# A change to a kernel

A Trainium2 kernel in Tile. Each change is traced through the code before it is run; then its result is given, and at the end why.

## The inputs

From the reference program:

~~~python
D_MODEL = 2048
BATCH = 1
SEQ = 256
DEPTH = 1
MLA_HEADS = 16
MLA_Q_RANK = 512
MLA_KV_RANK = 512
MLA_NOPE = 128
MLA_ROPE = 64
MLA_V = 128
MLA_QK_DIM = MLA_NOPE + MLA_ROPE
ROPE_THETA = 10000.0
FOX_HEADS = 16
FOX_HEAD_DIM = 128
FOX_FORGET_BIAS = 2.0
MLA_WIDTH = MLA_HEADS * MLA_V
FOX_WIDTH = FOX_HEADS * FOX_HEAD_DIM
MIX_WIDTH = MLA_WIDTH + FOX_WIDTH
Q_BLOCK = 128
PEER_HEADS = 8
PEER_QUERY_DIM = 256
PEER_HALF = PEER_QUERY_DIM // 2
PEER_N_KEYS = 128
PEER_N_EXPERTS = PEER_N_KEYS * PEER_N_KEYS
PEER_TOPK = 16
PEER_BLOCK = 128
NORM_EPS = 1e-6
IN_SPLIT_SIZES = (MLA_Q_RANK, MLA_KV_RANK, MLA_ROPE,
                  FOX_WIDTH, FOX_WIDTH, FOX_WIDTH, FOX_HEADS,
                  MLA_WIDTH, FOX_WIDTH)
IN_WIDTH = sum(IN_SPLIT_SIZES)
IN_SPLIT_POINTS = tuple(sum(IN_SPLIT_SIZES[:i + 1]) for i in range(len(IN_SPLIT_SIZES) - 1))
DEPTH_2 = 2
CHUNK = 64
LEFT_CHUNKS = 8
BAND = (LEFT_CHUNKS + 1) * CHUNK
MAX_REL = 128
N_MEM = 256
MIX_WIDTH_2 = D_MODEL
def setup_inputs(seed=0):
    out = dict(first_inputs(seed))
    for name, value in second_inputs(seed + 1).items():
        if name != "x":
            out[name + "_2"] = value
    return out
def setup_inputs(seed=0):
    import zlib
    import numpy as np
    out = dict(_drawn_inputs(seed))
    spreads = {}
    factors = {'mix_norm_g': 3.499,
     'b_gate': 6.941,
     'mla_q_latent_g': 7.222,
     'mla_kv_latent_g': 6.316,
     'mla_q_norm_g': 7.723,
     'mla_k_norm_g': 7.638,
     'fox_q_norm_g': 5.064,
     'fox_k_norm_g': 5.705,
     'mem_2': 7.218,
     'a_rel_bias_2': 8.0,
     'b_gate_w_2': 3.529,
     'b_gate_b_2': 8.0,
     'b_norm_g_2': 8.0,
     'w_mem_kv_2': 6.137}
    for name, (base, spread) in spreads.items():
        noise = np.random.default_rng([zlib.crc32(name.encode()), seed]).standard_normal(out[name].shape)
        drawn = base * np.exp(spread * noise) if base else spread * noise
        out[name] = __import__('jax').numpy.asarray(drawn.astype(out[name].dtype))
    for name, factor in factors.items():
        out[name] = (out[name] * factor).astype(out[name].dtype)
    return out
~~~

## The kernel

This version passes the check below. Parts that the changes do not touch are left out, as marked.

~~~python
import numpy as np
import concourse.bacc as _bacc
import concourse.bass as bass
import concourse.tile as tile
from concourse import bass_utils, mybir
from concourse._compat import with_exitstack
F = mybir.dt.float32
R = mybir.dt.float32r
B16 = mybir.dt.bfloat16
I32 = mybir.dt.int32
U32 = mybir.dt.uint32
AF = mybir.ActivationFunctionType
OP = mybir.AluOpType
AX = mybir.AxisListType
P = 128
# ... lines 16 to 22 left out
SLOTS = {"b64": 24, "b512": 6, "k1": 6, "k2": 9, "k4": 21, "k16": 1}
SIZES = {"b64": 64, "b512": 512, "k1": 1024, "k2": 2048, "k4": 4096, "k16": 16384}
RAW_BUFS = 3
SPLIT_BUFS = 3
AHEAD = 2
@with_exitstack
def tile_kernel(ctx, tc, a, o):
# ... lines 30 to 33 left out
    wp = ctx.enter_context(tc.tile_pool(name="wp", bufs=SPLIT_BUFS))
    dp = ctx.enter_context(tc.tile_pool(name="dp", bufs=1, space=bass.MemoryType.DRAM))
    ps = ctx.enter_context(tc.tile_pool(name="ps", bufs=2, space=bass.MemoryType.PSUM))
    V, S, G, PE = nc.vector, nc.scalar, nc.gpsimd, nc.tensor
    uid = [0]
    def new(shape, dt=F, cls=None):
        n = 4 if dt != B16 else 2
        for s in shape[1:]:
            n *= s
        if cls is None:
            cls = next(c for c in SIZES if SIZES[c] >= n)
        uid[0] += 1
        return ar.tile(list(shape), dt, tag=cls, bufs=SLOTS[cls], name=f"{cls}_{uid[0]}")
    def const(shape, name, dt=F):
        return cp.tile(list(shape), dt, tag=name, name=name)
    def psum(tag, shape=(P, 512), dt=F):
        uid[0] += 1
        return ps.tile(list(shape), dt, tag=tag, bufs=4 if tag == "acc" else 2, name=f"{tag}_{uid[0]}")
    def row(ap, n, off=0, parts=P):
        return bass.AP(tensor=ap.tensor, offset=off, ap=[[0, parts], [1, n]])
    def load(dst, src, q=None):
        (q or nc.sync).dma_start(dst, src)
# ... lines 56 to 77 left out
    def later(n, fn):
        def gen():
            for _ in range(n):
                yield
            fn()
        return spawn(gen())
# ... lines 84 to 87 left out
    def parts(i, kt):
        n = 1 if i == 0 else 2 if i == 1 else kt
        return [slice(k, k + n) for k in range(0, kt, n)]
    def load_raw(i):
        if i < len(srcs):
            ap, kt, n = srcs[i]
            t = wp.tile([P, kt, n], F, tag="raw", bufs=RAW_BUFS, name=f"raw{i}")
            for k in parts(i, kt):
                load(t[:, k], ap[:, k])
            raws[i] = t
    def split(i):
        if i < len(srcs):
            _, kt, n = srcs[i]
            r = raws.pop(i)
            hi = wp.tile([P, kt, n], R, tag="whi", bufs=SPLIT_BUFS, name=f"whi{i}")
            lo = wp.tile([P, kt, n], R, tag="wlo", bufs=SPLIT_BUFS, name=f"wlo{i}")
            for k in parts(i, kt):
                S.copy(hi[:, k], r[:, k])
                V.tensor_sub(lo[:, k], r[:, k], hi[:, k].bitcast(F))
            splits[i] = (hi, lo)
# ... lines 108 to 121 left out
    def mm3(out, xh, xl, wh, wl, first, last):
        PE.matmul(out, xh, wh, start=first, stop=False)
        PE.matmul(out, xh, wl, start=False, stop=False)
        PE.matmul(out, xl, wh, start=False, stop=last)
    def sel(x, k):
        return x[k // 4][:, k % 4] if isinstance(x, list) else x[:, k]
    def chunk(src_list, xs, after, before=None, n=512):
        def fn():
# ... lines 130 to 132 left out
            acc = [psum("acc") for _ in range(2)]
            k0, np_ = 0, len(src_list)
            for pi in range(np_):
                kt = src_list[pi][1]
                hi, lo = nxt()
                for k in range(kt):
                    for tt in range(2):
                        tk = slice(tt * P, tt * P + P)
                        mm3(acc[tt][:, :n], sel(xh, k0 + k)[:, tk], sel(xl, k0 + k)[:, tk], hi[:, k], lo[:, k],
# ... lines 142 to 149 left out
    ident = const([P, P], "ident")
    identb = const([P, P], "identb", B16)
    maskb = const([P, P], "maskb", B16)
    nhalf = const([P, 16], "nhalf")
    def rstd(ss, n, inv, eps, scale=None):
        r = new([P, n])
        G.tensor_scalar(r, ss, inv, eps, op0=OP.mult, op1=OP.add)
        G.tensor_tensor(r, r, nhalf[:, :n], op=OP.pow)
        return r
    def transposes(ins, evac):
        for b0 in range(0, len(ins), 2):
            nb = min(2, len(ins) - b0)
            pt = psum("bt", (P, 2, 256))
            for b in range(nb):
                for tt in range(2):
                    PE.transpose(pt[:, b, tt * P:(tt + 1) * P], ins[b0 + b][tt], ident)
            evac(b0, nb, pt[:, :nb])
    def evac_split(hi, lo, gain=None):
        def f(b0, nb, pt):
            if gain is None:
                S.copy(hi[:, b0:b0 + nb], pt)
                V.tensor_sub(lo[:, b0:b0 + nb], pt, hi[:, b0:b0 + nb].bitcast(F))
            else:
                for b in range(nb):
                    g = gain[:, b0 + b:b0 + b + 1]
                    S.activation(hi[:, b0 + b], pt[:, b], AF.Copy, scale=g)
                    V.scalar_tensor_tensor(lo[:, b0 + b], pt[:, b], g, hi[:, b0 + b].bitcast(F),
                                           op0=OP.mult, op1=OP.subtract)
        return f
    def square_sums(dst, src, scale):
        junk = new([P, src.shape[2]], cls="b512" if src.shape[2] <= 128 else "k2")
        for j in range(src.shape[1]):
            S.activation(junk, src[:, j], AF.Square, scale=scale, accum_out=dst[:, j:j + 1])
    def heads4(ap):
        return ap.rearrange("p (h d) -> p h d", h=4)
    def bcast(r, n):
        return r.unsqueeze(2).to_broadcast([P, r.shape[1], n])
    def log_sigmoid(x, n, parts=P):
        t, u, w = (new([parts, n]) for _ in range(3))
        V.tensor_scalar(t, x, -1.0, None, op0=OP.mult)
        V.tensor_tensor(t, t, x, op=OP.min)
# ... lines 191 to 193 left out
        V.tensor_scalar(u, t, 1.0, None, op0=OP.add)
        V.tensor_scalar(w, u, -1.0, None, op0=OP.add)
# ... lines 196 to 202 left out
        V.tensor_scalar(x, x, 0.0, None, op0=OP.min)
        V.tensor_sub(x, x, t)
    def causal_heads(parts, extra, bias, vt, y):
        prob, probT, rs = {}, {}, {}
        def scores(h):
            pp = parts(h)
            sc = psum("bs", (P, 3, P))
            for q1 in range(2):
                out = sc[:, 1:3].rearrange("p a b -> p (a b)") if q1 else sc[:, 0]
                n = 256 if q1 else P
                for i, (qT, kT) in enumerate(pp):
                    PE.matmul(out, qT[:, q1 * P:(q1 + 1) * P], kT[:, :n], start=i == 0,
# ... lines 215 to 218 left out
            if bias is not None:
                src = new([P, 3, P], cls="k2")
                b = bias(h)
                V.tensor_tensor(src[:, 1:3], sc[:, 1:3], b, op=OP.add)
                V.tensor_tensor(src[:, 0], sc[:, 0], b[:, 1], op=OP.add)
            m = new([P, 4])
            pr = new([P, 3, P], cls="k2")
# ... lines 226 to 232 left out
        def trans(h):
            pr = prob.pop(h)
            pt = psum("bt", (P, 3, P))
            for i in range(3):
                PE.transpose(pt[:, i], pr[:, i], ident)
            t = new([P, 3, P], cls="k2")
            V.tensor_copy(t, pt)
            probT[h] = t
        def values(h):
            t, r = probT.pop(h), rs.pop(h)
            py = psum("bs", (P, 2, P))
            PE.matmul(py[:, 0], t[:, 0], vt[:, 0, h], start=True, stop=True)
            PE.matmul(py[:, 1], t[:, 1], vt[:, 0, h], start=True, stop=False)
            PE.matmul(py[:, 1], t[:, 2], vt[:, 1, h], start=False, stop=True)
            for tt in range(2):
                S.activation(y[:, tt, h], py[:, tt], AF.Copy, scale=r[:, tt:tt + 1])
# ... lines 249 to 256 left out
    st = {}
    def start():
        gm = const([P, KT], "g_mix")
        V.memset(nhalf, -0.5)
        st["x"] = ([], [])
        for i in range(4):
            xr = new([P, 4, 256])
            xh, xl = new([P, 4, 256], R), new([P, 4, 256], R)
            for k in parts(i, 4):
                load(xr[:, k], a["xT"][:, 4 * i:4 * i + 4][:, k])
                if i == 0 and k.start == 0:
                    load(gm, a["g_mix"])
# ... lines 269 to 271 left out
            for j in range(4):
                g = gm[:, 4 * i + j:4 * i + j + 1]
                S.activation(xh[:, j], xr[:, j], AF.Copy, scale=g)
                V.scalar_tensor_tensor(xl[:, j], xr[:, j], g, xh[:, j].bitcast(F), op0=OP.mult, op1=OP.subtract)
# ... lines 276 to 280 left out
    def start2():
        q = nc.gpsimd
        xt = new([P, 2, D], cls="k16")
        st["xt0"] = xt
        for tt in range(2):
            load(xt[:, tt], a["x"][:, tt])
        for nm, shape in (("g_lat", [P, 8]), ("g_heads", [P, 8])):
            st[nm] = const(shape, nm)
            load(st[nm], a[nm], q)
        load(ident, a["c_ident"], q)
        tmp = new([P, 192])
        st["pos"], st["freq"] = new([P, 2], I32), tmp[:, 160:192]
        load(st["pos"], a["positions"], q)
        load(st["freq"], row(a["c_freq"], 32), q)
        for i, nm in enumerate(("q", "k")):
            st["g_rope_" + nm] = tmp[:, 64 * i:64 * i + 64]
            load(st["g_rope_" + nm], row(a["g_rope_" + nm], 64), q)
        st["b_forget"] = const([P, 16], "b_forget")
        load(st["b_forget"], row(a["b_forget"], 16), q)
        st["causal"] = new([P, P])
        load(st["causal"], a["c_causal"], q)
        st["tri"], st["ones"] = const([P, P], "tri"), const([P, P], "ones")
        load(st["tri"], a["c_tri"], q)
        spawn(start2_gen())
    def start2_gen():
        xt = st["xt0"]
        rx = const([P, 2], "rx")
        st["rx"] = rx
        ss, part = new([P, 2]), new([P, 2, 4])
        for tt in range(2):
            square_sums(part[:, tt], heads4(xt[:, tt]), 1.0)
            yield
        V.tensor_reduce(ss, part, axis=AX.X, op=OP.add)
        r = rstd(ss, 2, 1.0 / D, EPS)
        G.tensor_copy(rx, r)
        V.memset(st["ones"], 1.0)
        V.tensor_copy(identb, ident)
        V.tensor_copy(maskb, st.pop("causal"))
        gk = st["g_heads"]
        st["gq_mla"], st["gq_fox"] = const([P, 1], "gq_mla"), const([P, 1], "gq_fox")
        for nm, i, d in (("gq_mla", 0, 192.0), ("gq_fox", 2, 128.0)):
            V.tensor_mul(st[nm], gk[:, i:i + 1], gk[:, i + 1:i + 2])
            V.tensor_scalar(st[nm], st[nm], d ** -0.5, None, op0=OP.mult)
    def rope_tables():
        spawn(rope_tables_gen())
    def rope_tables_gen():
# ... lines 327 to 329 left out
        for tt in range(2):
            V.tensor_scalar(ang[:, tt], fr, pf[:, tt:tt + 1], None, op0=OP.mult)
        yield
        magic = 12582912.0
        V.tensor_scalar(k, ang, 0.5 / PI, magic, op0=OP.mult, op1=OP.add)
        V.tensor_scalar(k, k, magic, None, op0=OP.subtract)
        rest = 2 * PI
        for bits in (7, 11, 15, None):
            c = rest if bits is None else np.floor(rest * 2.0 ** bits) / 2.0 ** bits
            rest -= c
            V.scalar_tensor_tensor(ang, k, -float(c), ang, op0=OP.mult, op1=OP.add)
# ... lines 341 to 344 left out
        S.activation(t, ang, AF.Sin, scale=0.5)
        yield
        V.tensor_mul(cs, t, t)
        V.tensor_scalar(cs, cs, -2.0, 1.0, op0=OP.mult, op1=OP.add)
        for nm, scale in (("q", 192.0 ** -0.5), ("k", 1.0)):
            g = st["g_rope_" + nm]
            tb = const([P, 2, 4, 32], "rope_" + nm)
            for tt in range(2):
                for i, (half, tr) in enumerate(((0, cs), (1, sn), (0, sn), (1, cs))):
                    V.scalar_tensor_tensor(tb[:, tt, i], g[:, half * 32:half * 32 + 32], scale, tr[:, tt],
                                           op0=OP.mult, op1=OP.mult)
            st["rope_" + nm] = tb
    def rope(dst, src, tb, tt, nh):
        def t(i):
            return tb[:, tt, i].unsqueeze(1).to_broadcast([P, nh, 32])
        x1, x2, o1, o2 = src[:, :, 0:32], src[:, :, 32:64], dst[:, :, 0:32], dst[:, :, 32:64]
        t1 = new([P, nh, 32])
        t2 = new([P, nh, 32])
        G.tensor_tensor(t1, x1, t(0), op=OP.mult)
        G.tensor_tensor(t2, x2, t(1), op=OP.mult)
        G.tensor_tensor(o1, t1, t2, op=OP.subtract)
        t1 = new([P, nh, 32])
        t2 = new([P, nh, 32])
        G.tensor_tensor(t1, x1, t(2), op=OP.mult)
        G.tensor_tensor(t2, x2, t(3), op=OP.mult)
        G.tensor_tensor(o2, t1, t2, op=OP.add)
    def latent_cols(which, c0, c1):
        def after(acc):
# ... lines 373 to 375 left out
            for tt in range(2):
                S.activation(tok[:, tt, c0:c1], acc[tt][:, 0:c1 - c0], AF.Copy, scale=st["rx"][:, tt:tt + 1])
            if c1 < 512:
                return
            if "lat" not in st:
                st["lat"] = new([P, 2, 2, 4, 256], R, cls="k16")
            hi, lo = (st["lat"][:, which == "ckv", i] for i in range(2))
            st[which] = (hi, lo)
            def gen():
# ... lines 385 to 389 left out
                for tt in range(2):
                    V.tensor_scalar(tok[:, tt], tok[:, tt], r[:, tt:tt + 1], None, op0=OP.mult)
                yield
                g = st["g_lat"][:, 0:4] if which == "cq" else st["g_lat"][:, 4:8]
                transposes([[tok[:, tt, b * P:(b + 1) * P] for tt in range(2)] for b in range(4)],
                           evac_split(hi, lo, g))
            spawn(gen())
        return after
    def kv_after(acc):
        latent_cols("ckv", 296, 512)(acc)
        kpe_after([t[:, 216:296] for t in acc])
    def kpe_after(acc):
        kp = const([P, 2, 1, 64], "kpe")
        kr = const([P, 2, 1, 64], "kpe_rot")
        ssk = const([P, 2], "kpe_ss")
        lf = new([P, 2, 16])
        bf = st["b_forget"]
        for tt in range(2):
# ... lines 408 to 415 stand in the diff
                square_sums(ssk[:, tt:tt + 1], kp[:, tt], 1.0)
# ... lines 417 to 427 stand in the diff
        later(2, lambda: load(yd[i], y.rearrange("p a h d -> p a (h d)")))
    def norm_heads(acc, ss0, inv, key, gain, extra_scale=None, rope_src=None):
        outT = new([P, 4, 256])
        st[key] = outT
        ropeT = None
        if rope_src is not None:
            ropeT = new([P, 2, 256])
            st[key + "_r"] = ropeT
        tok = new([P, 2, 4, P])
        for tt in range(2):
            f = tok[:, tt].rearrange("p h d -> p (h d)")
            if extra_scale is None:
                S.copy(f, acc[tt])
            else:
                S.activation(f, acc[tt], AF.Copy, scale=extra_scale[:, tt:tt + 1])
        def gen():
# ... lines 444 to 446 left out
            if ss0 is not None:
                for tt in range(2):
                    G.tensor_tensor(ss[:, tt * 4:tt * 4 + 4], ss[:, tt * 4:tt * 4 + 4], ss0(tt), op=OP.add)
            r = rstd(ss, 8, inv, EPS)
            yield
            for tt in range(2):
                V.tensor_tensor(tok[:, tt], tok[:, tt], bcast(r[:, tt * 4:tt * 4 + 4], P), op=OP.mult)
            if rope_src is not None:
                rt = new([P, 2, 4, 64])
                for tt in range(2):
                    G.tensor_tensor(rt[:, tt], rope_src(tt), bcast(r[:, tt * 4:tt * 4 + 4], 64), op=OP.mult)
            yield
            def ev(b0, nb, pt):
                if gain is None:
                    S.copy(outT[:, b0:b0 + nb], pt)
                else:
                    S.activation(outT[:, b0:b0 + nb], pt, AF.Copy, scale=gain)
# ... lines 464 to 470 left out
    def att_runner():
        while True:
# ... lines 473 to 475 left out
            for _ in att_queue.pop(0):
                yield
    def fox(g):
        def q_after(acc):
            st["fq_task"] = norm_heads(acc, None, 1.0 / P, ("fqT", g)[0] + str(g), st["gq_fox"], st["rx"])
        def k_after(acc):
            st["fk_task"] = norm_heads(acc, None, 1.0 / P, "fkT" + str(g), None, st["rx"])
        def v_after(acc):
            vt = new([P, 2, 4, P])
            for tt in range(2):
                S.activation(vt[:, tt].rearrange("p h d -> p (h d)"), acc[tt], AF.Copy, scale=st["rx"][:, tt:tt + 1])
            def gen():
                qT, kT = st.pop("fqT" + str(g)), st.pop("fkT" + str(g))
                for t in (st["fq_task"], st["fk_task"]):
                    while not t.done:
# ... lines 491 to 497 stand in the diff
            fq, fk = st["fq_task"], st["fk_task"]
            def wait():
                while not (fq.done and fk.done):
                    yield
                yield from gen()
            return spawn(wait())
        return q_after, k_after, v_after
    def q_rope_after(j):
        def after(acc):
            raw = new([P, 2, 8, 64])
            rot = new([P, 2, 8, 64])
            sq = new([P, 2, 8])
            st["qrot", j], st["qss", j] = rot, sq
            for tt in range(2):
                S.copy(raw[:, tt].rearrange("p h d -> p (h d)"), acc[tt])
            def gen():
                for tt in range(2):
                    t = new([P, 8, 64])
                    G.tensor_tensor(t, raw[:, tt], raw[:, tt], op=OP.mult)
                    V.tensor_reduce(sq[:, tt], t, axis=AX.X, op=OP.add)
                    rope(rot[:, tt], raw[:, tt], st["rope_q"], tt, 8)
# ... lines 519 to 521 left out
    def mla(g):
# ... lines 523 to 527 left out
        def k_after(acc):
            st["mk", g] = norm_heads(acc, lambda tt: st["ssk"][:, tt:tt + 1].to_broadcast([P, 4]), 1.0 / 192,
                                     "mkT%d" % g, None, None,
                                     lambda tt: st["kr"][:, tt].to_broadcast([P, 4, 64]))
        def v_after(acc):
            vt = new([P, 2, 4, P])
            for tt in range(2):
                S.copy(vt[:, tt].rearrange("p h d -> p (h d)"), acc[tt])
            qT, qr, kT, kr = (st.pop(n % g) for n in ("mqT%d", "mqT%d_r", "mkT%d", "mkT%d_r"))
            tq, tk = st["mq", g], st["mk", g]
            def gen():
# ... lines 539 to 541 left out
                def parts(h):
                    pr = slice(64 * (h % 2), 64 * (h % 2) + 64)
                    return [(qT[:, h], kT[:, h]), (qr[pr, h // 2], kr[pr, h // 2])]
                def extra(h, out, diag, n):
                    PE.matmul(diag, identb, maskb, start=False, stop=True)
# ... lines 547 to 569 left out
    def gate(c):
        def before():
            bg = new([P, 512])
            load(bg, row(a["b_gate"], 512, off=512 * c))
            y = new([P, 2, 512])
            load(y, yd[c])
            st["gin", c] = (bg, y)
        def after(acc):
            bg, y = st.pop(("gin", c))
            hi, lo = new([P, 4, 256], R), new([P, 4, 256], R)
            st["mT", c] = (hi, lo)
            z = new([P, 2, 512])
            for tt in range(2):
                V.scalar_tensor_tensor(z[:, tt], acc[tt], st["rx"][:, tt:tt + 1], bg, op0=OP.mult, op1=OP.add)
            def gen():
                S.activation(z, z, AF.Sigmoid)
                G.tensor_tensor(z, z, y, op=OP.mult)
                yield
                yield
                transposes([[z[:, tt, b * P:(b + 1) * P] for tt in range(2)] for b in range(4)],
                           evac_split(hi, lo))
            st["mT_task", c] = spawn(gen())
        chunk(pieces(w1[13 + c]), xs, after, before=before)
    def wout(kg, first=False, last=False):
        for n in range(4):
            def fn(n=n):
                if first and n == 0:
                    xa = new([P, 2, D], cls="k16")
                    load(xa, a["x"])
                    st["xa"] = xa
                acc = [psum("acc") for _ in range(2)]
                for j in range(2):
# ... lines 602 to 604 left out
                    hi, lo = nxt()
                    for k in range(4):
                        for tt in range(2):
                            tk = slice(tt * P, tt * P + P)
                            mm3(acc[tt], mh[:, k, tk], ml[:, k, tk], hi[:, k], lo[:, k],
                                j == 0 and k == 0, j == 1 and k == 3)
                    if j == 1:
                        xa = st["xa"]
                        for tt in range(2):
                            xc = xa[:, tt, n * 512:(n + 1) * 512]
                            V.tensor_tensor(xc, acc[tt], xc, op=OP.add)
                        if last:
# ... lines 617 to 619 left out
    def x_ready(n):
        if n == 0:
            st["x_ss"] = new([P, 2, 4])
            st["h2"] = ([], [])
            gf = const([P, KT], "g_ffn")
            load(gf, a["g_ffn"])
            st["g_ffn"] = gf
        xa, hi, lo = st["xa"], new([P, 4, 256], R), new([P, 4, 256], R)
        st["h2"][0].append(hi)
        st["h2"][1].append(lo)
        def gen():
# ... lines 631 to 634 left out
            transposes([[xa[:, tt, (4 * n + b) * P:(4 * n + b + 1) * P] for tt in range(2)] for b in range(4)],
                       evac_split(hi, lo, st["g_ffn"][:, 4 * n:4 * n + 4]))
            if n == 3:
                ss = new([P, 2])
                V.tensor_reduce(ss, st["x_ss"], axis=AX.X, op=OP.add)
                r = rstd(ss, 2, 1.0 / D, EPS)
                rh = const([P, 2], "rh")
                G.tensor_copy(rh, r)
                st["rh"] = rh
                load(xd, xa)
# ... lines 645 to 664 left out
    wout(1, last=True)
    gd = dp.tile([8, P, P, 32], F, name="gd")
    ad = dp.tile([32, P, 1024], F, name="ad")
    xd = dp.tile([P, 2, D], F, name="xd")
    slot = {}
    def peer_start():
        sk = [new([P, 8, P]) for _ in range(2)]
        for i in range(2):
            load(sk[i], a["sub_keys"][:, 8 * i:8 * i + 8])
        io = const([P, P], "iota")
        load(io, row(a["c_iota"], P))
        st["sk"], st["iota"] = sk, io
        for nm in ("s", "i"):
            slot[nm] = new([P, 2, KT, 16], cls="k2")
        t = new([P, 3, 2, P])
        for i, nm in enumerate(("i1", "i2", "gt")):
            slot[nm] = t[:, i]
    def peer_q(c):
        def after(acc):
            tok = new([P, 2, 512])
            for tt in range(2):
                S.activation(tok[:, tt], acc[tt], AF.Copy, scale=st["rh"][:, tt:tt + 1])
            qT = new([P, 4, 256])
            def gen():
                yield
                transposes([[tok[:, tt, b * P:(b + 1) * P] for tt in range(2)] for b in range(4)],
                           lambda b0, nb, pt: S.copy(qT[:, b0:b0 + nb], pt))
                yield
                scs = []
                for tt in range(2):
                    p4 = psum("bs", (P, 4, P))
                    for b in range(4):
                        PE.matmul(p4[:, b], qT[:, b, tt * P:(tt + 1) * P], st["sk"][c // 2][:, 4 * (c % 2) + b],
                                  start=True, stop=True)
                    sc = new([P, 4, P])
                    S.copy(sc, p4)
# ... lines 701 to 718 left out
    def route():
# ... lines 720 to 723 left out
        sT = {"i1": t[:, 0], "i2": t[:, 1]}
        ghT, glT = new([P, 256], R), t[:, 2]
        for tt in range(2):
            s, ix = slot["s"][:, tt], slot["i"][:, tt]
            ts, tp = new([P, 8, 16]), new([P, 8, 16])
            for h in range(8):
                cand = new([P, 16, 16])
                V.tensor_tensor(cand, s[:, 2 * h].unsqueeze(2).to_broadcast([P, 16, 16]),
                                s[:, 2 * h + 1].unsqueeze(1).to_broadcast([P, 16, 16]), op=OP.add)
                top16(ts[:, h], tp[:, h], cand.rearrange("p a b -> p (a b)"), 256)
                yield
            hi, lo = new([P, 8, 16]), new([P, 8, 16])
            V.tensor_scalar(hi, tp, 1.0 / 16, -0.46875, op0=OP.mult, op1=OP.add)
            V.tensor_scalar(hi, hi, 12582912.0, None, op0=OP.add)
            V.tensor_scalar(hi, hi, 12582912.0, None, op0=OP.subtract)
            V.scalar_tensor_tensor(lo, hi, -16.0, tp, op0=OP.mult, op1=OP.add)
            i16 = st["iota"][:, :16]
            for which, sel, nm in ((0, hi, "i1"), (1, lo, "i2")):
                for h0 in range(0, 8, 2):
                    eq = new([P, 2, 16, 16], cls="k2")
                    V.tensor_tensor(eq, sel[:, h0:h0 + 2].unsqueeze(3).to_broadcast([P, 2, 16, 16]),
                                    i16.unsqueeze(1).unsqueeze(1).to_broadcast([P, 2, 16, 16]), op=OP.is_equal)
                    src = ix.rearrange("p (h c) k -> p h c k", c=2)[:, h0:h0 + 2, which]
                    G.tensor_tensor(eq, eq, src.unsqueeze(2).to_broadcast([P, 2, 16, 16]), op=OP.mult)
                    V.tensor_reduce(slot[nm][:, tt, 16 * h0:16 * h0 + 32].rearrange("p (h k) -> p h k", h=2), eq,
                                    axis=AX.X, op=OP.add)
                    yield
            nm8, sm = new([P, 8]), new([P, 8])
            V.tensor_scalar(nm8, ts[:, :, 0], -1.0, None, op0=OP.mult)
            V.tensor_tensor(ts, ts, nm8.unsqueeze(2).to_broadcast([P, 8, 16]), op=OP.add)
            S.activation(ts, ts, AF.Exp)
            V.tensor_reduce(sm, ts, axis=AX.X, op=OP.add)
            V.reciprocal(sm, sm)
            V.tensor_tensor(slot["gt"][:, tt].rearrange("p (h k) -> p h k", h=8), ts,
                            sm.unsqueeze(2).to_broadcast([P, 8, 16]), op=OP.mult)
            yield
            pt = psum("bt", (P, 3, P))
            for i, nm in enumerate(("i1", "i2", "gt")):
                PE.transpose(pt[:, i], slot[nm][:, tt], ident)
            tk = slice(tt * P, tt * P + P)
            V.tensor_copy(sT["i1"][:, tk], pt[:, 0])
            V.tensor_copy(sT["i2"][:, tk], pt[:, 1])
            S.copy(ghT[:, tk], pt[:, 2])
            V.tensor_sub(glT[:, tk], pt[:, 2], ghT[:, tk].bitcast(F))
            yield
            for tb in range(4 * tt, 4 * tt + 4):
                stage = new([P, P, 32])
                ohs = None
# ... lines 772 to 793 stand in the diff
                yield
    def expert_u(c):
        def after(acc):
            tok = new([P, 2, 512])
            for tt in range(2):
                V.tensor_scalar(tok[:, tt], acc[tt], st["rh"][:, tt:tt + 1], None, op0=OP.mult)
            aT = new([P, 4, 256])
            def gen():
                yield
                transposes([[tok[:, tt, b * P:(b + 1) * P] for tt in range(2)] for b in range(4)],
                           lambda b0, nb, pt: S.activation(aT[:, b0:b0 + nb], pt, AF.Gelu))
                yield
                yield
                load(ad[c], aT.rearrange("p a b -> p (a b)"))
            st["u", c] = spawn(gen())
        def before():
            if c == 30:
                st["route"].finish()
                later(2, lambda: (gate_in(0), gate_in(1)))
# ... lines 813 to 816 left out
    def gate_in(c):
        at, gt = new([P, 4, 256]), new([P, 8, 4, 32])
        load(at.rearrange("p a b -> p (a b)"), ad[c])
        load(gt.rearrange("p b i t -> p b (i t)"),
             gd[:, :, 4 * c:4 * c + 4].rearrange("b p i t -> p b (i t)"))
        st["vin", c] = (at, gt)
    def gate_mul(c):
        at, gt = st.pop(("vin", c))
        hi, lo = new([P, 4, 256], R), new([P, 4, 256], R)
        V.tensor_tensor(at.rearrange("p i (b t) -> p i b t", b=8), at.rearrange("p i (b t) -> p i b t", b=8),
                        gt.rearrange("p b i t -> p i b t"), op=OP.mult)
        S.copy(hi, at)
        V.tensor_sub(lo, at, hi.bitcast(F))
        st["w", c] = (hi, lo)
    def expert_v(c0, last):
        for n in range(4):
            def fn(n=n):
                if n == 0 and c0 == 0:
                    st["xa"] = new([P, 2, D], cls="k16")
                    load(st["xa"], xd)
                if n == 0 and not last:
                    gate_in(c0 + 2)
                    gate_in(c0 + 3)
                if n in (2, 3) and not last:
                    gate_mul(c0 + n)
                acc = [psum("acc") for _ in range(2)]
                for j in range(2):
                    wh, wl = st["w", c0 + j]
                    hi, lo = nxt()
                    for k in range(4):
                        for tt in range(2):
# ... lines 848 to 860 stand in the diff
                    tick()
            job([(a["peer_v"][c0 + j, n], 4, 512) for j in range(2)], fn)
    def mem_tile(j):
        if j == 0:
            st["mem"] = ([], [])
# ... lines 866 to 875 stand in the diff
        xa, hi, lo = st["xa"], new([P, 4, 256], R), new([P, 4, 256], R)
        st["x2"][0].append(hi)
        st["x2"][1].append(lo)
        def gen():
            yield
            transposes([[xa[:, tt, (4 * n + b) * P:(4 * n + b + 1) * P] for tt in range(2)] for b in range(4)],
                       evac_split(hi, lo))
            yield
        return spawn(gen())
    def to_heads(key, scale):
        def after(acc):
            tok = new([P, 2, 512])
            outT = new([P, 4, 256])
            st[key] = outT
            for tt in range(2):
                S.activation(tok[:, tt], acc[tt], AF.Copy, scale=scale)
# ... lines 892 to 897 left out
    def to_tokens(key):
        def after(acc):
            vt = new([P, 2, 4, P])
            st[key] = vt
            for tt in range(2):
                S.copy(vt[:, tt].rearrange("p h d -> p (h d)"), acc[tt])
# ... lines 904 to 907 left out
    def gate_logits(l):
        def after(acc):
            tok = new([P, 2, 16])
            for tt in range(2):
                S.copy(tok[:, tt], acc[tt])
            lg = new([P, 2, 256])
            st["lg"] = lg
            gw, gb = new([16, 256]), new([P, 256])
            load(gw, a["gate_w"][l])
            load(gb, row(a["gate_b"], 256, off=256 * l))
            def gen():
                yield
                pt = psum("bt", (16, 2, P))
                for tt in range(2):
                    PE.transpose(pt[:, tt], tok[:, tt], ident)
                lrT = new([16, 2, P])
                V.tensor_copy(lrT, pt)
                yield
                pl = psum("bs", (P, 2, 256))
                for tt in range(2):
                    PE.matmul(pl[:, tt], lrT[:, tt], gw, start=True, stop=True)
                V.tensor_tensor(lg, pl, gb.unsqueeze(1).to_broadcast([P, 2, 256]), op=OP.add)
                f = lg.rearrange("p a b -> p (a b)")
                yield from log_sigmoid(f, 512)
                V.tensor_scalar(f, f, 1.0 / 16, None, op0=OP.mult)
            st["lg_task"] = spawn(gen())
        return after
    def gla(l):
        qkT, vt, lg = st["bqk"], st["bv"], st["lg"]
# ... lines 937 to 953 stand in the diff
                kx = new([P, P])
                for tt in range(2):
                    tk = slice(tt * P, tt * P + P)
                    q, k = qkT[:, hp, tk], qkT[:, 2 + hp, tk]
                    lgh = lg[:, tt, hp * P:hp * P + P]
                    for i in range(2):
                        pe = psum("bs", (P, 4, P))
                        if i == 0 or tt == 0:
                            PE.matmul(pe, lgh, Nm[:, 4 * i:4 * i + 4], start=True, stop=True)
                        else:
                            PE.matmul(pe[:, 0:3], lgh, Nm[:, 4:7], start=True, stop=True)
                            PE.matmul(pe[:, 3], lgh, Nx, start=True, stop=True)
                        S.activation(f[:, 4 * i:4 * i + 4], pe, AF.Exp)
                    V.tensor_tensor(qf, f, q.unsqueeze(1).to_broadcast([P, 8, P]), op=OP.mult)
                    V.tensor_tensor(f, f, k.unsqueeze(1).to_broadcast([P, 8, P]), op=OP.mult)
                    if tt == 0:
                        G.tensor_copy(kx, f[:, 7])
                    yield
                    for e in range(2):
                        pr, h = slice(64 * e, 64 * e + 64), 2 * hp + e
                        prod, at = new([P, 8, P]), new([P, P])
                        for i in range(2):
                            pa = psum("bs", (P, 4, P))
                            for s in range(4):
                                if 4 * i + s < 7:
                                    PE.matmul(pa[:, s], f[pr, 4 * i + s], qf[pr, 4 * i + s], start=True, stop=True)
                                else:
                                    PE.matmul(pa[:, s], k[pr], q[pr], start=True, stop=True)
                            V.tensor_tensor(prod[:, 4 * i:4 * i + 4], pa, msk[:, 4 * i:4 * i + 4], op=OP.mult)
                        V.tensor_reduce(at, prod.rearrange("p l i -> p i l"), axis=AX.X, op=OP.add)
                        if tt:
                            px = psum("bt", (P, P))
                            PE.matmul(px, kx[pr], qf[pr, 7], start=True, stop=True)
                            ax = new([P, P])
                            S.copy(ax, px)
                        yield
                        po = psum("bs", (P, P))
                        if tt:
                            PE.matmul(po, ax, vt[:, 0, h], start=True, stop=False)
                        PE.matmul(po, at, vt[:, tt, h], start=not tt, stop=True)
                        S.copy(y[:, tt, h], po)
                        S.activation(at, po, AF.Square, accum_out=ss[:, tt, h:h + 1])
            r = rstd(ss.rearrange("p a b -> p (a b)"), 8, 1.0 / P, EPS)
            for tt in range(2):
                V.tensor_tensor(y[:, tt], y[:, tt], bcast(r[:, 4 * tt:4 * tt + 4], P), op=OP.mult)
                G.tensor_tensor(y[:, tt], y[:, tt], gg.unsqueeze(1).to_broadcast([P, 4, P]), op=OP.mult)
        st["y_task", 2] = spawn(gen())
    def band(l, g):
        qT, kT, vt = st["aq"], st["ak"], st["av"]
# ... lines 1003 to 1013 stand in the diff
        qT, kT, vt = st["mq"], st["memk"], st["memv"]
        tq, tk = st["mq_task"], st["memk_task"]
        y = new([P, 2, 4, P])
        st["y", 3] = y
        def gen():
            while not (tq.done and tk.done):
                yield
            pend = {}
            for s in range(6):
                if s >= 2:
                    h = s - 2
                    pT, r = pend.pop(("t", h))
                    py = psum("bs", (P, 2, P))
                    for tt in range(2):
                        for m in range(2):
                            PE.matmul(py[:, tt], pT[:, 2 * tt + m], vt[:, m, h], start=m == 0, stop=m == 1)
                    for tt in range(2):
                        S.activation(y[:, tt, h], py[:, tt], AF.Copy, scale=r[:, tt:tt + 1])
                if 1 <= s <= 4:
                    h = s - 1
                    pr, r = pend.pop(("p", h))
                    pt = psum("bt", (P, 4, P))
                    for i in range(4):
                        PE.transpose(pt[:, i], pr[:, i // 2, (i % 2) * P:(i % 2) * P + P], ident)
# ... lines 1038 to 1040 left out
                if s < 4:
                    h = s
                    sc = psum("bs", (P, 2, 256))
                    for tt in range(2):
                        PE.matmul(sc[:, tt], qT[:, h, tt * P:tt * P + P], kT[:, h], start=True, stop=True)
# ... lines 1046 to 1054 left out
    def z_gate(i):
        def after(acc):
# ... lines 1057 to 1061 left out
            hi, lo = new([P, 4, 256], R), new([P, 4, 256], R)
            st["yT"][0].append(hi)
            st["yT"][1].append(lo)
            for tt in range(2):
                S.activation(z[:, tt], acc[tt], AF.Silu)
            G.tensor_tensor(z, z, y.rearrange("p a h d -> p a (h d)"), op=OP.mult)
            def gen():
                yield
                transposes([[z[:, tt, b * P:(b + 1) * P] for tt in range(2)] for b in range(4)], evac_split(hi, lo))
            st["yT_task", i] = spawn(gen())
        return after
    def out2(l):
        def rows(n):
            gb = new([P, 2, 512])
            load(gb[:, 0], row(a["ln_g"], 512, off=D * l + 512 * n))
            load(gb[:, 1], row(a["ln_b"], 512, off=D * l + 512 * n))
            st["gb", n] = gb
        def gen():
            xa, mv = st["xa"], st["stats"]
            ag, nb = new([P, 2, 2]), new([P, 2])
            for tt in range(2):
                V.bn_aggr(ag[:, tt], mv[:, tt])
            r = rstd(ag[:, :, 1], 2, 1.0, LN_EPS)
            V.scalar_tensor_tensor(nb, ag[:, :, 0], -1.0, r, op0=OP.mult, op1=OP.mult)
            for n in range(4):
                gb = st.pop(("gb", n))
                for tt in range(2):
# ... lines 1089 to 1095 stand in the diff
                    yield
                    x2_ready(n)
            if l == 0:
                yield
                load(xd, xa)
        for n in range(4):
            def fn(n=n):
                if n == 0:
                    st["stats"] = new([P, 2, 4, 6])
                if n == 2:
                    for i in range(4):
                        rows(i)
                yh, yl = st["yT"]
                acc = [psum("acc") for _ in range(2)]
                for pi in range(4):
                    if n == 0:
                        st["yT_task", pi].finish()
                    hi, lo = nxt()
                    for k in range(4):
                        for tt in range(2):
                            tk = slice(tt * P, tt * P + P)
                            mm3(acc[tt], yh[pi][:, k, tk], yl[pi][:, k, tk], hi[:, k], lo[:, k],
                                pi == 0 and k == 0, pi == 3 and k == 3)
                    if pi == 3:
                        xa = st["xa"]
                        for tt in range(2):
                            xc = xa[:, tt, n * 512:(n + 1) * 512]
                            V.scalar_tensor_tensor(xc, xc, ALPHA, acc[tt], op0=OP.mult, op1=OP.add)
                            V.bn_stats(st["stats"][:, tt, n], xc)
                        if n == 3:
                            st["ln_task"] = spawn(gen())
                    if n == 1 and l == 0:
                        mem_tile(pi)
                    tick()
            job(pieces(a["w_out_2"][l, n]), fn)
    def layer(l):
# ... lines 1132 to 1139 left out
        def to_pairs(acc, b, scale):
            tok, outT = new([P, 2, 256]), st["bqk"]
            for tt in range(2):
                S.activation(tok[:, tt], acc[tt][:, 0:256], AF.Copy, scale=scale)
# ... lines 1144 to 1159 left out
        def reload():
            st["xa"] = new([P, 2, D], cls="k16")
            load(st["xa"], xd)
# ... lines 1163 to 1186 left out
def prep(inp):
# ... lines 1188 to 1235 left out
    d["gate_w"], d["gate_b"], d["b_norm_g"] = ca(f("b_gate_w_2")), ca(f("b_gate_b_2")), ca(f("b_norm_g_2"))
# ... lines 1237 to 1241 left out
    d["a_bias"] = ca(np.stack([far, near], 3).transpose(0, 2, 1, 3, 4))
    lev = np.zeros((128, 8, 128), np.float32)
    msk = np.zeros((128, 8, 128), np.float32)
    for s, h in enumerate((64, 32, 16, 8, 4, 2, 1)):
# ... lines 1246 to 1248 left out
        msk[:, s] = (t // (2 * h) == u // (2 * h)) & ((t // h < u // h) if h == 64 else (t // h != u // h))
    lev[:, 7] = ii[:, None] > ii[None, :]
    msk[:, 7] = ii[:, None] == ii[None, :]
    d["c_levels"], d["c_masks"] = lev, msk
    d["c_cross"] = (ii[:, None] <= ii[None, :]).astype(np.float32)
# ... lines 1254 to 1259 left out
def kernel(**inputs):
# ... lines 1261 to 1264 left out
    out = nc.dram_tensor("out_0_dram", (P, 2, D), F, kind="ExternalOutput").ap()
# ... lines 1266 to 1271 left out
~~~

## The check

Each version is built for the chip and then run in the instruction-level simulator with its race detector on. The run must end, and the outputs must be finite and agree with the reference within bounds. A version can fail by a data race, a semaphore race, a deadlock, NaN or inf, wrong values, a read of memory that it has not written, or a refusal by the build. The simulator fills memory that was never written with NaN and refuses most reads of bytes that still belong to an earlier tile. Tile gives a tile its slot at its first write; tiles of one tag take their slots in the order in which the code first writes them, while other ready work may be reordered; a deadlock over slots is found when the kernel is built. The race detector takes semaphore waits and drains, with what follows from them, as order. Queue order serves between TensorE's matmuls and transposes, except in the row-tile case below; on another engine it does not order a compute instruction's write after an earlier compute instruction's read, whatever the distance. It also counts as data races, when nothing orders them, two engines on one PSUM bank and 32-partition quadrant, reads included; two matmuls from different row tiles of one tiling mode into one bank and quadrant; and two Pool instructions in which different Q7 cores both read or both write the same 16 partitions, the cores being counted from each operand's start partition. A wait on an engine's compute instruction covers its earlier compute instructions. Most reads of SBUF or PSUM bytes last written under another tensor's name are refused, padding included.

## Change 1, to the kernel above

~~~diff
--- before.py
+++ after.py
@@ -408,8 +408,8 @@
             r = st["rx"][:, tt:tt + 1]
             V.tensor_scalar(kp[:, tt, 0], acc[tt][:, 0:64], r, None, op0=OP.mult)
             V.scalar_tensor_tensor(lf[:, tt], acc[tt][:, 64:80], r, bf, op0=OP.mult, op1=OP.add)
-        cum = const([16, 256], "cum")
-        st["kr"], st["ssk"], st["cum"] = kr, ssk, cum
+        cum, cumb, pick = const([80, 256], "cum"), const([80, 256], "cumb", B16), const([80, 16], "pick", B16)
+        st["kr"], st["ssk"], st["cum"], st["pick"] = kr, ssk, cumb, pick
         def gen():
             yield
             for tt in range(2):
@@ -417,11 +417,24 @@
                 rope(kr[:, tt], kp[:, tt], st["rope_k"], tt, 1)
             yield from log_sigmoid(lf.rearrange("p a b -> p (a b)"), 32)
             yield
-            pc = psum("bs", (16, 2, P))
-            PE.matmul(pc[:, 0], lf[:, 0], st["tri"], start=True, stop=True)
-            PE.matmul(pc[:, 1], lf[:, 0], st["ones"], start=True, stop=False)
-            PE.matmul(pc[:, 1], lf[:, 1], st["tri"], start=False, stop=True)
-            S.activation(cum, pc.rearrange("p a b -> p (a b)"), AF.Copy, scale=-1.0)
+            rep3 = new([P, 2, 80])
+            V.memset(rep3, 0.0)
+            for i in range(3):
+                V.tensor_scalar(rep3[:, :, 32 * i:32 * i + 16], lf, -1.0, None, op0=OP.mult)
+            yield
+            pc = psum("bs", (80, 2, P))
+            PE.matmul(pc[:, 0], rep3[:, 0], st["tri"], start=True, stop=True)
+            PE.matmul(pc[:, 1], rep3[:, 0], st["ones"], start=True, stop=False)
+            PE.matmul(pc[:, 1], rep3[:, 1], st["tri"], start=False, stop=True)
+            S.copy(cum, pc.rearrange("p a b -> p (a b)"))
+            V.memset(pick, 0.0)
+            yield
+            for i in range(3):
+                r = slice(32 * i, 80)
+                V.tensor_copy(cumb[r], cum[r])
+                if i < 2:
+                    V.tensor_sub(cum[r], cum[r], cumb[r])
+                V.tensor_copy(pick[32 * i:32 * i + 16], ident[32 * i:32 * i + 16, 32 * i:32 * i + 16])
         spawn(gen())
     yd = dp.tile([8, P, 2, 512], F, name="yd")
     def store_y(i, y):
@@ -491,7 +504,7 @@
                         yield
                 y = new([P, 2, 4, P])
                 def extra(h, out, diag, n):
-                    PE.matmul(out, ident[:16, 4 * g + h:4 * g + h + 1].to_broadcast([16, P]), st["cum"][:, :n], start=False, stop=False)
+                    PE.matmul(out, st["pick"][:, 4 * g + h:4 * g + h + 1].to_broadcast([80, P]), st["cum"][:, :n], start=False, stop=False)
                     PE.matmul(diag, identb, maskb, start=False, stop=True)
                 yield from causal_heads(lambda h: [(qT[:, h], kT[:, h])], extra, None, vt, y)
                 store_y(4 + g, y)
@@ -772,22 +785,23 @@
                 for t0 in list(range(32 * tb, 32 * tb + 32, 4)) + [None]:
                     prev, ohs = ohs, None
                     if t0 is not None:
-                        ohs = (t0, *(new([P, 4, P], R) for _ in range(3)))
+                        ohs = (t0, *new([P, 4, P], R), new([P, 2, 2, P], R), new([P, 2, 2, P], R))
                         io = st["iota"]
                         for j in range(4):
                             t = t0 + j
                             G.tensor_scalar(ohs[1][:, j], io, sT["i1"][:, t:t + 1], None, op0=OP.is_equal)
-                            for dst, g in ((ohs[2], ghT.bitcast(F)), (ohs[3], glT)):
-                                V.tensor_scalar(dst[:, j], io, sT["i2"][:, t:t + 1], g[:, t:t + 1],
+                            for i, g in enumerate((ghT.bitcast(F), glT)):
+                                V.tensor_scalar(ohs[2 + j // 2][:, j % 2, i], io, sT["i2"][:, t:t + 1], g[:, t:t + 1],
                                                 op0=OP.is_equal, op1=OP.mult)
                     if prev is not None:
-                        p0, oh, rh, rl = prev
-                        pg = psum("bs", (P, 4, P))
-                        for j in range(4):
-                            PE.matmul(pg[:, j], oh[:, j], rh[:, j], start=True, stop=False)
-                            PE.matmul(pg[:, j], oh[:, j], rl[:, j], start=False, stop=True)
-                        q = p0 - 32 * tb
-                        S.copy(stage[:, :, q:q + 4], pg.rearrange("p j i -> p i j"))
+                        for i in range(2):
+                            pg = psum("bs", (P, 2, 2, P))
+                            for j in range(2):
+                                PE.matmul(pg[:, j], prev[1][:, 2 * i + j], prev[2 + i][:, j], start=True, stop=True)
+                            q = prev[0] - 32 * tb + 2 * i
+                            dst = stage[:, :, q:q + 2]
+                            S.copy(dst, pg[:, :, 0].rearrange("p j i -> p i j"))
+                            V.tensor_tensor(dst, pg[:, :, 1].rearrange("p j i -> p i j"), dst, op=OP.add)
                     if t0 is not None:
                         yield
                 later(0, lambda tb=tb, stage=stage: load(gd[tb], stage))
@@ -848,13 +862,14 @@
                             tk = slice(tt * P, tt * P + P)
                             mm3(acc[tt], wh[:, k, tk], wl[:, k, tk], hi[:, k], lo[:, k],
                                 j == 0 and k == 0, j == 1 and k == 3)
+                    if last and n < 2:
+                        mem_tile(2 * n + j)
                     if j == 1:
                         xa = st["xa"]
                         for tt in range(2):
                             xc = xa[:, tt, n * 512:(n + 1) * 512]
                             V.tensor_tensor(xc, acc[tt], xc, op=OP.add)
                         if last:
-                            mem_tile(n)
                             x2_ready(n)
                             if n == 3:
                                 load(xd, xa)
@@ -866,10 +881,12 @@
         raw = new([P, 4, 256])
         load(raw, a["memT"][:, 4 * j:4 * j + 4])
         hi, lo = new([P, 4, 256], R), new([P, 4, 256], R)
-        S.copy(hi, raw)
-        G.tensor_tensor(lo, raw, hi.bitcast(F), op=OP.subtract)
         st["mem"][0].append(hi)
         st["mem"][1].append(lo)
+        def make():
+            S.copy(hi, raw)
+            G.tensor_tensor(lo, raw, hi.bitcast(F), op=OP.subtract)
+        later(2, make)
     def x2_ready(n, plain=True):
         if n == 0:
             st["x2"] = ([], [])
@@ -937,17 +954,17 @@
         tq, tl = st["bqk_task"], st["lg_task"]
         y = new([P, 2, 4, P])
         st["y", 2] = y
+        ws = new([P, 4, 8, P], cls="k16")
+        Nm, msk, f, qf = (ws[:, i] for i in range(4))
+        Nx = new([P, P])
+        load(Nm, a["c_levels"])
+        load(msk, a["c_masks"])
+        load(Nx, a["c_cross"])
+        gg = new([P, P])
+        load(gg, row(a["b_norm_g"], P, off=P * l))
         def gen():
             while not (tq.done and tl.done):
                 yield
-            ws = new([P, 4, 8, P], cls="k16")
-            Nm, msk, f, qf = (ws[:, i] for i in range(4))
-            Nx = new([P, P])
-            load(Nm, a["c_levels"])
-            load(msk, a["c_masks"])
-            load(Nx, a["c_cross"])
-            gg = new([P, P])
-            load(gg, row(a["b_norm_g"], P, off=P * l))
             ss = new([P, 2, 4])
             yield
             for hp in range(2):
@@ -1003,11 +1020,11 @@
         tq, tk = st["aq_task"], st["ak_task"]
         y = new([P, 2, 4, P])
         st["y", g] = y
+        bs = new([P, 4, 2, P])
+        load(bs, a["a_bias"][l, :, 4 * g:4 * g + 4])
         def gen():
             while not (tq.done and tk.done):
                 yield
-            bs = new([P, 4, 2, P])
-            load(bs, a["a_bias"][l, :, 4 * g:4 * g + 4])
             yield from causal_heads(lambda h: [(qT[:, h], kT[:, h])], None, lambda h: bs[:, h], vt, y)
         st["y_task", g] = spawn(gen())
     def memory(l):
@@ -1089,7 +1106,7 @@
                     xc = xa[:, tt, n * 512:(n + 1) * 512]
                     S.activation(xc, xc, AF.Identity, scale=r[:, tt:tt + 1], bias=nb[:, tt:tt + 1])
                     V.tensor_tensor(xc, xc, gb[:, 0], op=OP.mult)
-                    V.tensor_tensor(xc, xc, gb[:, 1], op=OP.add)
+                    (G if l == 1 and tt else V).tensor_tensor(xc, xc, gb[:, 1], op=OP.add)
                     if l == 1:
                         load(o[:, tt, n * 512:(n + 1) * 512], xc)
                 if l == 0:
~~~

### Trace

1. The hunks in order.
- kpe_after consts: `cum` grows from [16,256] to [80,256] fp32. `cumb` [80,256] and `pick` [80,16], both bf16, are new, and `st["cum"]` now names `cumb`.
- kpe_after gen: adds `rep3` [P,2,80] (640 bytes, tag k1), a `pc` of 80 partitions in tag bs, and a three-step bf16 split on partitions 0:80, 32:80 and 64:80.
- fox `extra`: lhsT is now a `pick` column and the contraction has 80 rows.
- route: the one-hot tuple `ohs`, its writers, the matmuls, and the evacuation (S copy, then V add).
- expert_v and mem_tile: `mem_tile(2 * n + j)` for n < 2, with the copies delayed by `later(2, make)`.
- gla and band: `ws`, `Nx`, `gg` and `bs` are allocated and loaded before the generator.
- out2: one add goes to G for l == 1, tt == 1.

2. kpe_after, `rep3`. `V.memset(rep3, 0.0)` covers 2 × 80 columns. The three `tensor_scalar` calls write columns 0:16, 32:48 and 64:80 from `lf` [P,2,16], with matching shapes. Columns 16:32 and 48:64 remain zero. The matmul takes lhsT [128,80] and rhs [128,128] into 80 partitions. `pc` has 256 fp32 columns, 1024 bytes, half a bank. The second `start=True` comes after `pc[:, 0]` is complete; it clears bits and leaves data alone. The group in `pc[:, 1]` then accumulates its two products in order. All bytes read by `S.copy(cum, ...)` are written.

3. The split. At i=0 `cumb[0:80]` takes bf16 of `cum`, and `cum` becomes the residue. At i=1 rows 32:80 take bf16 of the residue and subtract again. At i=2 rows 64:80 take the third piece. Rows 0:16, 32:48 and 64:80 therefore hold pieces one, two and three, about 24 bits together. Are the values selected right? `pick[32*i:32*i+16]` receives `ident[32*i:32*i+16, 32*i:32*i+16]`, a 16×16 identity. For head c, column c has a one in rows c, 32+c and 64+c, so the product is the sum of the three pieces. The old scale of -1.0 is now in `rep3`. The arithmetic holds.

4. Operand rules in the split. `V.tensor_sub(cum[r], cum[r], cumb[r])` has both SBUF inputs starting at the same partition, so the different-quadrant hang described in the Trainium skill's VectorE page does not arise. The range 32:80 starts at partition 32 and spans 48 partitions, crossing a quadrant edge. Is such a span legal for one instruction? The Trainium skill does not say what span a start at 32 allows. This stays open as a second risk of a build refusal.

5. fox `extra`. lhsT is `pick[:, 4g+h]` broadcast to [80,128], with rhs `cumb[:, :n]`; both are bf16. The output is fp32 PSUM inside an open group, start=False, so it adds. The names match their writers: `pick` and `cumb` are written by the kpe generator, a few yields after kv_after. The order of jobs before the first fox head lies in left-out lines and cannot be confirmed here.

6. route, the tuple. The old line was `ohs = (t0, *(new([P, 4, P], R) for _ in range(3)))`: the star unpacked a generator of three tiles, giving four entries. The new line is `ohs = (t0, *new([P, 4, P], R), new([P, 2, 2, P], R), new([P, 2, 2, P], R))`. What does the star bind to here? In Python it binds to the single call `new([P, 4, P], R)`, and that call returns `ar.tile(...)`, one tile rather than a list or a generator. The other two calls are plain entries. The star therefore iterates over the [128,4,128] tile itself.

7. Two outcomes by hand at tt=0, tb=0, t0=0.
 a. The tile object is not iterable: the tuple expression raises at once and no kernel is built.
 b. It iterates by indexing its leading dimension: `ohs[1]` is then row 0, with the partition dimension dropped or cut to one partition, `ohs[2]` is row 1, `ohs[3]` is row 2, and the two [P,2,2,P] tiles sit at the tail.
 For (b), j=0: `ohs[1][:, 0]` is no [128,128] slice, while `io` is [128,128], so the output of `G.tensor_scalar` has the wrong shape. Then `ohs[2 + j // 2][:, j % 2, i]` indexes a row cut out of a three-dimensional tile; a row of rank two cannot take three indices. The build fails under (b) too.
 Could a printed line turn `new` into something returning a sequence? `return ar.tile(list(shape), dt, tag=cls, bufs=SLOTS[cls], name=...)` is its only return, and other callers slice the result directly. Nothing closes the question. This is the finding.

8. The rest of route, had the tuple been right. `[P,2,2,P]` is 2048 bytes, class k2, as before. One matmul streams `prev[2+i][:, j]` as 256 columns into `pg[:, j]`; two of them fill the 2 KiB bank, the second `start=True` finding the first complete. `S.copy(dst, ...)` reads hi, then V adds lo from the same bank. The order between them comes from `dst` and the same PSUM tile, which Tile tracks. V has one PSUM input and one SBUF input, which is legal. That design computes hi + lo, as before.

9. expert_v. The calls are n=0, j=0,1 giving 0,1 and n=1, j=0,1 giving 2,3: the same four tiles. `make` runs at the third tick after the call, so the last copies fall in n=2, before the block ends. `raw` is read after its load, and hi/lo are written in `make` before a later layer can read them.

10. gla and band. Tag k16 has one slot, and the first write of `ws` is now `load(Nm, ...)` at call time. If a reader of the old `xa` were traced after it, the build could find a slot cycle. The calls that place gla against x2_ready and reload are in left-out lines, so no fault is claimed. `bs` is 4096 bytes in k4, with 21 slots, loaded somewhat earlier.

11. out2. `G.tensor_tensor(xc, xc, gb[:, 1])` has only SBUF operands; the following store of `xc` depends on it and Tile gives the wait.

12. Weighing. The starred tile in route is met while the kernel is traced, before anything simulates, and it fails on every reading of step 7. The 48-partition range from partition 32 is a further possible refusal, in the same class. The slot order of `ws` is only possible, and is also found no earlier than the build. The forecast is that the build does not produce a kernel.

Verdict before the run: the build refuses it (chance of passing: 3 in 100).

### Result

The version was refused by the build.

~~~text
AssertionError: TensorCopy input 0 (cum_660) accesses 48 partitions starting at partition 32; an SBUF/PSUM operand of a non-DMA instruction must start at partition 0 (up to 128 partitions), 64 (up to 64) or 32 or 96 (up to 32)
  line 146, in fn: tick()
  line 75, in tick: t.step()
  line 63, in step: next(self.gen)
  line 434, in gen: V.tensor_copy(cumb[r], cum[r])
~~~

## Trying a fix

Step 4 left this risk open. `cum_660` is the [80,256] tile `cum`. At i = 1, `r = slice(32 * i, 80)` is 32:80, so `V.tensor_copy(cumb[r], cum[r])` reads 80 - 32 = 48 partitions from 32, where at most 32 may be taken. The added `r` line set it off; 0:80 at i = 0 and 64:80 at i = 2 are allowed. A repair must keep both pieces of work at i = 1 in legal spans: 32:64 and 64:80, for the copy and the subtraction alike. This keeps the three-piece split. The build stopped before `route`, where the star of `*new([P, 4, P], R)` unpacks a single tile, as step 6 says; it is dropped too.

~~~diff
--- before.py
+++ after.py
@@ -431,8 +431,8 @@
             yield
             for i in range(3):
-                r = slice(32 * i, 80)
-                V.tensor_copy(cumb[r], cum[r])
-                if i < 2:
-                    V.tensor_sub(cum[r], cum[r], cumb[r])
+                for r in ((slice(0, 80),), (slice(32, 64), slice(64, 80)), (slice(64, 80),))[i]:
+                    V.tensor_copy(cumb[r], cum[r])
+                    if i < 2:
+                        V.tensor_sub(cum[r], cum[r], cumb[r])
                 V.tensor_copy(pick[32 * i:32 * i + 16], ident[32 * i:32 * i + 16, 32 * i:32 * i + 16])
         spawn(gen())
@@ -786,5 +786,5 @@
                     prev, ohs = ohs, None
                     if t0 is not None:
-                        ohs = (t0, *new([P, 4, P], R), new([P, 2, 2, P], R), new([P, 2, 2, P], R))
+                        ohs = (t0, new([P, 4, P], R), new([P, 2, 2, P], R), new([P, 2, 2, P], R))
                         io = st["iota"]
                         for j in range(4):
~~~

All spans become 0:80, 32:64 and 64:80, each within the stated limits, and rows 64:80 still pass through both subtractions before the third copy. The tuple has its four entries, so the later indexing fits. No tile is added. What remains is hidden behind the refusal: the earlier claim of the single k16 slot by `ws`, whose order rests on left-out lines, and the delayed copies of `mem_tile`. These keep the chance well below certain. Chance of passing: 77 in 100.

The patched version was refused by the build.

~~~text
ValueError: Not enough space for pool "wp" with 72 kb per partition, max_allocated=0 in MemoryType.SB. There was 71.84375 kb per partition left
  Pool allocated at kernel.py:34
  line 1284, in kernel: tile_kernel(tc, aps, out)
~~~

### A second try, on top of the first

The span refusal is gone, and a shortage that it hid now shows: the first patch added no tile. Pool `wp` needs 72 kb: `raw`, `whi` and `wlo`, three buffers each, at 4 x 512 x 4 = 8192 bytes. Only 71.84375 kb were left, so 160 bytes are missing. In `kpe_after`, `cum` keeps 1024 bytes per partition, its row count costing nothing, but the change adds `cumb` at 256 x 2 = 512 bytes and `pick` at 16 x 2 = 32, both through `const`. A repair must free at least 160 bytes without shrinking `wp`. The fp32 `cum` no longer needs a lasting place: `st["cum"]` names `cumb`, and `cum` is last read in the split. Taken from `new`, it uses a `k1` slot of exactly 1024 bytes.

~~~diff
--- before.py
+++ after.py
@@ -409,5 +409,5 @@
             V.tensor_scalar(kp[:, tt, 0], acc[tt][:, 0:64], r, None, op0=OP.mult)
             V.scalar_tensor_tensor(lf[:, tt], acc[tt][:, 64:80], r, bf, op0=OP.mult, op1=OP.add)
-        cum, cumb, pick = const([80, 256], "cum"), const([80, 256], "cumb", B16), const([80, 16], "pick", B16)
+        cum, cumb, pick = new([80, 256]), const([80, 256], "cumb", B16), const([80, 16], "pick", B16)
         st["kr"], st["ssk"], st["cum"], st["pick"] = kr, ssk, cumb, pick
         def gen():
~~~

The constants shrink by 1024 bytes against 160 missing, so `wp` fits. The `k1` tag has six slots; `cum` takes one at `S.copy(cum, ...)` and gives it back after the last copy of the split, whose inputs wait for no later `k1` tile, so a cycle there is unlikely. Rows 0:80 are all written before use. The early `ws` in the one k16 slot and the delayed copies of `mem_tile` remain untested. Chance of passing: 77 in 100.

The patched version passed the check.

The run confirms that legal spans and the freed constant together let the version build and pass; it was not run on a chip. The patch cures both refusals for the check and gives up only the lasting place of `cum`, which now shares six `k1` slots. The unstarred tuple was not tested alone. The first try's "What remains is hidden behind the refusal" listed no shortage of SBUF, yet that came next.

## Why change 1 failed

The deciding rule comes from the first message: a non-DMA operand that starts at partition 32 may cover up to 32 partitions. Before the change `cum` had 16 partitions from 0 and was written by one `S.activation`, so no span of `cum` began at partition 32.

The second rule is one of space. An SBUF tile takes its bytes on every partition, however few rows it has, and constants stay for the whole kernel. The growth of `cum` from 16 to 80 rows therefore cost nothing, but `cumb` and `pick` added 544 bytes. With 160 bytes missing, the version before the change had 384 bytes to spare.

On a chip. The build refuses this version, so no program exists and nothing reaches a chip.

The trace in hindsight. The forecast of a build refusal was right, but its leading cause was not what the build met. Step 7 took the starred `*new([P, 4, P], R)` as "the finding", and step 12 ranked the partition range as "a further possible refusal". Step 4 had found that range and left it open; the result settles it as illegal.

The star was never reached, so its effect was not run. The patched version drops it. Step 7's account of both readings of a tile under the star is a guess about unseen builder behaviour.

No step added up SBUF. Step 1 listed `cumb` and `pick` as new constants, and their bytes caused the second refusal. Steps 5 and 10 rested on left-out lines; the patched version passed with the hunks of both in place. The counts of `rep3` (640 bytes), `pc` (1024 bytes) and `bs` (4096 bytes) hold.

To carry over. When a change slices partitions of an SBUF or PSUM operand of a non-DMA instruction, work out start and count, on every loop trip where they are computed: 0 allows 128, 64 allows 64, 32 or 96 allows 32. Check this in trace order before ranking a later fault above it. When it adds constants, add up their bytes per partition as well, since the last pool may no longer fit.
